# A change to a kernel

A Trainium2 kernel in raw Bass. Each change is traced through the code before it is run; then its result is given, and at the end why.

## The inputs

From the reference program:

~~~python
D_MODEL = 1024
BATCH = 1
SEQ = 1024
DEPTH = 1
PLE_DIM = 256
EPS = 1e-6
HG_HEADS = 4
HG_DK = 128
HG_DV = 128
HG_WIDTH = HG_HEADS * HG_DK
HG_CHUNK = 64
RET_HEADS = 4
RET_DK = 128
RET_DV = 256
RET_QK_WIDTH = RET_HEADS * RET_DK
RET_V_WIDTH = RET_HEADS * RET_DV
RET_CHUNK = 128
ROPE_BASE = 10000.0
IN_SPLITS = [HG_WIDTH, HG_WIDTH, HG_WIDTH, HG_WIDTH,
             RET_QK_WIDTH, RET_QK_WIDTH, RET_V_WIDTH, RET_V_WIDTH,
             D_MODEL, D_MODEL]
IN_TOTAL = sum(IN_SPLITS)
N_GROUPS = 4
EXPERTS_PER_GROUP = 8
N_EXPERTS = N_GROUPS * EXPERTS_PER_GROUP
TOP_K_IN_GROUP = 2
D_EXPERT = 256
kernel_name = 'hybrid_hgrn2_retention_hmoe_block'
_drawn_inputs = setup_inputs
def setup_inputs(seed: int = 0) -> dict:
    key = jax.random.key(seed)
    ks = jax.random.split(key, 24)
    f32 = jnp.float32
    def nrm(k, shape, fan):
        return jax.random.normal(k, shape, f32) * (fan ** -0.5)
    def gain(k, shape):
        return 1.0 + 0.02 * jax.random.normal(k, shape, f32)
    return {
        'x': jax.random.normal(ks[0], (BATCH, SEQ, D_MODEL), f32),
        'p': jax.random.normal(ks[1], (DEPTH, BATCH, SEQ, PLE_DIM), f32),
        'mix_norm': gain(ks[2], (DEPTH, D_MODEL)),
        'w_in': nrm(ks[3], (DEPTH, D_MODEL, IN_TOTAL), D_MODEL),
        'hg_lb_logits': 0.5 * jax.random.normal(ks[4], (DEPTH + 1, HG_WIDTH), f32),
        'hg_norm': gain(ks[5], (DEPTH, HG_DV)),
        'ret_norm': gain(ks[6], (DEPTH, RET_DV)),
        'w_branch_a': nrm(ks[7], (DEPTH, HG_WIDTH, D_MODEL), HG_WIDTH),
        'w_branch_b': nrm(ks[8], (DEPTH, RET_V_WIDTH, D_MODEL), RET_V_WIDTH),
        'w_out': nrm(ks[9], (DEPTH, D_MODEL, D_MODEL), D_MODEL),
        'ffn_norm': gain(ks[10], (DEPTH, D_MODEL)),
        'w_router_group': nrm(ks[11], (DEPTH, D_MODEL, N_GROUPS), D_MODEL),
        'b_router_group': 0.01 * jax.random.normal(ks[12], (DEPTH, N_GROUPS), f32),
        'w_router_expert': nrm(ks[13], (DEPTH, D_MODEL, N_EXPERTS), D_MODEL),
        'b_router_expert': 0.01 * jax.random.normal(ks[14], (DEPTH, N_EXPERTS), f32),
        'w_expert_gate': nrm(ks[15], (DEPTH, N_EXPERTS, D_MODEL, D_EXPERT), D_MODEL),
        'w_expert_up': nrm(ks[16], (DEPTH, N_EXPERTS, D_MODEL, D_EXPERT), D_MODEL),
        'w_expert_down': nrm(ks[17], (DEPTH, N_EXPERTS, D_EXPERT, D_MODEL), D_EXPERT),
        'ple_norm': gain(ks[18], (DEPTH, D_MODEL)),
        'w_ple_gate': nrm(ks[19], (DEPTH, D_MODEL, D_MODEL), D_MODEL),
        'w_ple_proj': nrm(ks[20], (DEPTH, PLE_DIM, D_MODEL), PLE_DIM),
        'final_norm': gain(ks[21], (D_MODEL,)),
    }
def setup_inputs(seed=0):
    import zlib
    import numpy as np
    out = dict(_drawn_inputs(seed))
    spreads = {}
    factors = {'hg_norm': 10.97,
     'ret_norm': 11.892,
     'b_router_group': 6.343,
     'b_router_expert': 14.468,
     'ple_norm': 64.0,
     'final_norm': 7.563,
     'ffn_norm': 3.167}
    for name, (base, spread) in spreads.items():
        noise = np.random.default_rng([zlib.crc32(name.encode()), seed]).standard_normal(out[name].shape)
        drawn = base * np.exp(spread * noise) if base else spread * noise
        out[name] = __import__('jax').numpy.asarray(drawn.astype(out[name].dtype))
    for name, factor in factors.items():
        out[name] = (out[name] * factor).astype(out[name].dtype)
    return out
~~~

## The kernel

This version passes the check below. Parts that the changes do not touch are left out, as marked.

~~~python
from contextlib import ExitStack
import numpy as np
import concourse.bass as bass
import concourse.mybir as mybir
F32 = mybir.dt.float32
F32R = mybir.dt.float32r
I32 = mybir.dt.int32
ALU = mybir.AluOpType
ACT = mybir.ActivationFunctionType
AX = mybir.AxisListType
P = 128
S = 1024
D = 1024
KT = D // P
TT = S // P
HALF = 512
EPS = 1e-6
HG_HEADS, HG_DK, HG_DV = 4, 128, 128
HG_CHUNK = 64
HG_NC = S // HG_CHUNK
RET_HEADS, RET_DK, RET_DV = 4, 128, 256
HG_W = HG_HEADS * HG_DV
RET_QK = RET_HEADS * RET_DK
RET_V = RET_HEADS * RET_DV
VW = HG_W + RET_V
HQ, HF, HI, HGATE = 0, HG_W, 2 * HG_W, 3 * HG_W
RQ = 4 * HG_W
RK = RQ + RET_QK
RV = RK + RET_QK
RGATE = RV + RET_V
GA = RGATE + RET_V
GB = GA + D
# ... lines 33 to 36 left out
DE = 256
PAIRS = 2 * S
OVER = (PAIRS - 1) // P
# ... lines 40 to 44 left out
CHUNKS = 3 * EXPERTS
# ... lines 46 to 50 left out
class Steps:
    def __init__(self, eng, sem, base=0):
        self.eng, self.sem, self.base, self.n = eng, sem, base, 0
    def add(self, ins):
# ... lines 55 to 57 left out
    def wait(self, n=None):
        self.eng.wait_ge(self.sem, self.base + (self.n if n is None else n))
# ... lines 60 to 62 left out
def over(eng, n, body):
    body(0)
    if n > 2:
        with eng.Fori(1, n - 1) as i:
            body(i)
    if n > 1:
        body(n - 1)
def at(i, n):
    return isinstance(i, int) and i == n
def first(i):
    return at(i, 0)
def bc(ap, dim, n):
    a = ap.unsqueeze(dim)
    shape = list(a.shape)
    shape[dim] = n
    return a.to_broadcast(shape)
class Memory:
# ... lines 80 to 85 left out
    def __init__(self, nc, stage):
        self.nc, self.stage, self.ctx = nc, stage, ExitStack()
# ... lines 88 to 91 left out
    def sb(self, name, shape, dt=F32):
        return self.ctx.enter_context(self.nc.sbuf_tensor(f"{self.stage}_{name}", shape, dt))
    def ps(self, name, shape):
        return self.ctx.enter_context(self.nc.psum_tensor(f"{self.stage}_{name}", shape, F32))
    def sem(self, name):
        self.sems.append(self.nc.alloc_semaphore(f"{self.stage}_{name}"))
# ... lines 98 to 193 stand in the diff
        nc.tensor.matmul(out, sh, mh, start=(k == 0), stop=False)
        nc.tensor.matmul(out, sh, ml, start=False, stop=False)
# ... lines 196 to 207 stand in the diff
        return (raw or m.sb(name + "_raw", [P, 2, kt, w]), m.sb(name + "_hi", [P, 2, kt, w], F32R),
                m.sb(name + "_lo", [P, 2, kt, w], F32R))
    def ask(self, sp, blocks, sources, loaded):
        sp.wait_ge(self.lo_ok, blocks)
        for u in range(2):
            sp.dma_start(self.raw[:, u], sources[u]).then_inc(loaded[u], 16)
    def load(self, sp, i, u, src, kt=KT):
        if first(i) and self.asked:
            return
        if not first(i):
            sp.wait_ge(self.lo_ok, 2 * i - 1 + u)
        sp.dma_start(self.raw[:, u, 0:kt], src).then_inc(self.loaded[u], 16)
    def split_hi(self, act, i, u, kt=KT):
        act.wait_ge(self.loaded[u], 16 * i + 16)
        if not first(i):
            act.wait_ge(self.used, self.per * (2 * i - 1 + u))
        self.nc.scalar.copy(self.hi[:, u, 0:kt], self.raw[:, u, 0:kt]).then_inc(self.hi_ok, 1)
    def split_lo(self, dve, i, u, kt=KT):
# ... lines 226 to 314 stand in the diff
    return [w_in[:, :, c:c + P] for c in cols]
def project_block(nc, pe, ring, kept, i, u, sums, per_done, then=None):
    pe.wait_ge(ring.lo_ok, 2 * i + u + 1)
    for half in range(2):
        cols = slice(half * HALF, (half + 1) * HALF)
        mm = three_passes(nc, sums[:, half, :],
                          [(ring.hi[:, u, k, :], ring.lo[:, u, k, :], kept["hT_hi"][:, k, cols],
                            kept["hT_lo"][:, k, cols]) for k in range(KT)])
    mm.then_inc(per_done, 1)
def hgrn_heads(nc, dram, kept):
    NL = len(LEVELS)
    with Memory(nc, "hgrn") as m:
        ga, gb_, gc = m.sb("sig_z", [P, S]), m.sb("sig_minus_z", [P, S]), m.sb("sig_q", [P, S])
        q, k, b = m.sb("q", [P, S]), m.sb("k", [P, S]), m.sb("b", [P, S])
        X = m.sb("scaled", [P, 3, S])
# ... lines 330 to 341 left out
        sums = m.ps("sums", [P, 2, 2, HALF])
        pairs = m.ps("pairs", [P, 2, TT, HG_CHUNK])
        kv = m.ps("kv", [P, 4, P])
        outs = m.ps("outs", [P, 4, HG_DV])
        consts, bound_d, bound, zeroed = m.sem("consts"), m.sem("bound_d"), m.sem("bound"), m.sem("zeroed")
        projected = m.sem("projected")
# ... lines 348 to 350 left out
        paired, masked = m.sem("paired"), m.sem("masked")
        since, tail_sub, tail = m.sem("since"), m.sem("tail_sub"), m.sem("tail")
        q_in_ok, k_out_ok = m.sem("q_in_ok"), m.sem("k_out_ok")
        k_turned, k_tok_ok = m.sem("k_turned"), m.sem("k_tok_ok")
# ... lines 355 to 361 stand in the diff
        block = m.block()
        @block.sync
        def _(sp):
            sp.dma_start(masks[:], dram["hg_masks"]).then_inc(consts, 16)
            sp.dma_start(reset[:], dram["hg_reset"]).then_inc(consts, 16)
            sp.dma_start(logits[:], dram["hg_lb_logits"]).then_inc(consts, 16)
# ... lines 368 to 370 left out
            ring.ask(sp, 2 * HG_HEADS, first_weights(dram, "reten"), kept["asked"]["reten"])
        @block.gpsimd
        def _(pool):
            def head(i):
                if not first(i):
                    pool.wait_ge(out_ok, 2 * i)
                nc.gpsimd.tensor_copy(v[:], values[:, :, bass.ds(i * HG_DV, HG_DV)]).then_inc(v_ok, 1)
# ... lines 378 to 385 stand in the diff
            act.wait_ge(bound, 2)
            def level(i, l):
                act.wait_ge(sub, 2 * NL * i + 2 * l + 2)
                nc.scalar.activation(X[:, l % 3, :], X[:, l % 3, :], ACT.Exp).then_inc(expd, 1)
            def gates(i):
                if not first(i):
# ... lines 392 to 394 left out
                act.wait_ge(projected, 2 * i + 1)
                nc.scalar.activation(ga[:], sums[:, 1].rearrange("p a b -> p (a b)"), ACT.Sigmoid).then_inc(sig, 1)
                nc.scalar.activation(gb_[:], sums[:, 1].rearrange("p a b -> p (a b)"), ACT.Sigmoid,
                                     scale=-1.0).then_inc(sig, 1)
                act.wait_ge(sig, 4 * i + 1)
                nc.scalar.activation(ga[:], ga[:], ACT.Ln, bias=lb[:, 1, bass.ds(i, 1)],
                                     scale=lb[:, 2, bass.ds(i, 1)]).then_inc(sig, 1)
# ... lines 402 to 407 left out
                act.wait_ge(projected, 2 * i + 2)
                nc.scalar.activation(gc[:], sums[:, 0].rearrange("p a b -> p (a b)"), ACT.Sigmoid).then_inc(sig, 1)
            gates(0)
            def head(i):
                def keys(half):
                    act.wait_ge(k_turned, 2 * i + half + 1)
                    nc.scalar.copy(k_tok[:, 4 * half:4 * half + 4, :], kv[:]).then_inc(k_tok_ok, 1)
# ... lines 415 to 426 left out
                for half in range(2):
                    act.wait_ge(out_ok, 2 * i + half + 1)
                    nc.scalar.copy(values[:, 4 * half:4 * half + 4, bass.ds(i * HG_DV, HG_DV)],
                                   outs[:]).then_inc(out_stored, 1)
            over(act, HG_HEADS, head)
        @block.vector
        def _(dve):
# ... lines 434 to 441 stand in the diff
            dve.wait_ge(bound, 2)
            def halves(t, h):
                v = t.rearrange("p (n two h) -> p n two h", two=2, h=h)
                return v[:, :, 0, :], v[:, :, 1, :]
            def exponents(l):
# ... lines 447 to 450 left out
                nc.vector.tensor_tensor(x_upper, upper, ref, ALU.subtract).then_inc(sub, 1)
                nc.vector.tensor_tensor(x_lower, ref, lower, ALU.subtract).then_inc(sub, 1)
            def gated(i):
                dve.wait_ge(sig, 4 * i + 2)
                nc.vector.tensor_scalar(k[:], gb_[:], lb[:, 2, bass.ds(i, 1)], None, ALU.mult).then_inc(qk, 1)
                dve.wait_ge(sig, 4 * i + 3)
                nc.vector.tensor_tensor_scan(b[:], reset[:], ga[:], 0.0, ALU.mult, ALU.add).then_inc(qk, 1)
# ... lines 458 to 461 left out
                nc.vector.tensor_tensor(ga[:].rearrange("p (n c) -> p n c", c=HG_CHUNK),
                                        bv[:, :, HG_CHUNK - 1:HG_CHUNK].to_broadcast([P, HG_NC, HG_CHUNK]), bv,
                                        ALU.subtract).then_inc(tail_sub, 1)
                dve.wait_ge(sig, 4 * i + 4)
                nc.vector.tensor_tensor(q[:], sums[:, 0].rearrange("p a b -> p (a b)"), gc[:], ALU.mult).then_inc(qk, 1)
            gated(0)
            def head(i):
                dve.wait_ge(qk, 3 * i + 3)
                def products(l):
                    h = LEVELS[l]
                    x_lower, x_upper = halves(X[:, l % 3, :], h)
                    dve.wait_ge(expd, NL * i + l + 1)
                    nc.vector.tensor_tensor(x_upper, x_upper, halves(q[:], h)[1], ALU.mult).then_inc(mul, 1)
                    nc.vector.tensor_tensor(x_lower, x_lower, halves(k[:], h)[0], ALU.mult).then_inc(mul, 1)
                def mask(n):
# ... lines 477 to 481 left out
                    nc.vector.copy_predicated(scores[:], bc(masks[:, l, :], 1, TT), pairs[:, n % 2]).then_inc(masked, 1)
                def states(g):
                    dve.wait_ge(kv_ok, 2 * i + g + 1)
                    for c in range(8 * g, min(8 * g + 8, SU)):
                        if c:
                            dve.wait_ge(state_ok, SU * i + c)
                        nc.vector.scalar_tensor_tensor(
                            out=state[:, c + 1, :], in0=state[:, c, :],
                            scalar=ends[:, c:c + 1],
                            in1=(kv, outs)[c % 2][:, (c // 2) % 4, :], op0=ALU.mult, op1=ALU.add).then_inc(state_ok, 1)
# ... lines 492 to 528 left out
        def _(pe):
# ... lines 530 to 539 left out
            def head(i):
                def pair(n):
# ... lines 542 to 618 left out
def retention_heads(nc, dram, kept):
    NC = TT
    with Memory(nc, "reten") as m:
        raw = m.sb("raw", [P, 2, S])
# ... lines 623 to 634 left out
        sums = m.ps("sums", [P, 2, 2, HALF])
        keys_ps = m.ps("keys", [P, 4, P])
        pairs = m.ps("pairs", [P, 4, P])
        kv = m.ps("kv", [P, 2, RET_DV])
        outs = m.ps("outs", [P, 2, RET_DV])
        consts, zeroed = m.sem("consts"), m.sem("zeroed")
        projected, copied, swap_ok = m.sem("projected"), m.sem("copied"), m.sem("swap_ok")
# ... lines 642 to 646 left out
        ring = Ring(nc, m, KT, P, projected, slots=kept["weight_slots"], asked=kept["asked"]["reten"])
        values, ident = kept["values"], kept["ident"]
        w_in = dram["w_in"].rearrange("(k p) c -> p k c", p=P)
        SU = NC - 1
        H = P // 2
        block = m.block()
        @block.sync
        def _(sp):
# ... lines 655 to 669 left out
        def _(pool):
            def head(i):
                if not first(i):
                    pool.wait_ge(out_ok, 4 * i)
                nc.gpsimd.tensor_copy(v[:], values[:, :, bass.ds(HG_W + i * RET_DV, RET_DV)]).then_inc(v_ok, 1)
            over(pool, RET_HEADS, head)
        @block.scalar
        def _(act):
# ... lines 678 to 680 left out
            def head(i):
# ... lines 682 to 691 left out
                def keys(half):
                    act.wait_ge(consts, 16 * 6)
                    act.wait_ge(k_turned, 2 * i + half + 1)
                    nc.scalar.activation(k_tok[:, 4 * half:4 * half + 4, :], keys_ps[:], ACT.Copy,
                                         scale=to_state[:, bass.ds(i, 1)]).then_inc(k_tok_ok, 1)
# ... lines 697 to 810 left out
def gate_heads(nc, dram, kept):
    NJ = VW // P
    HG_PAIRS = HG_W // (2 * P)
    HEADS = HG_HEADS + RET_HEADS
    with Memory(nc, "gate") as m:
        values, y_hi, y_lo, ident = kept["values"], kept["y_hi"], kept["y_lo"], kept["ident"]
        sq = m.sb("sq", [P, VW])
        mean, root, rstd = (m.sb(n, [P, TT, HEADS]) for n in ("mean", "root", "rstd"))
        hg_gain, ret_gain = m.sb("hg_gain", [P, 1]), m.sb("ret_gain", [P, 2])
        scaled = m.sb("scaled", [P, TT, P])
# ... lines 821 to 823 left out
        turned = m.ps("turned", [P, 2, TT, P])
        consts = m.sem("consts")
        squared, reduced = m.sem("squared"), m.sem("reduced")
        means, rooted, rstd_ok = m.sem("means"), m.sem("rooted"), m.sem("rstd_ok")
        projected, scaled_ok, turned_ok = m.sem("projected"), m.sem("scaled_ok"), m.sem("turned_ok")
        silu_ok, y_ok, hi_ok, lo_ok = m.sem("silu_ok"), m.sem("y_ok"), m.sem("hi_ok"), m.sem("lo_ok")
        ring = Ring(nc, m, KT, P, projected, slots=kept["weight_slots"], asked=kept["asked"]["gate"])
        w_in = dram["w_in"].rearrange("(k p) c -> p k c", p=P)
        block = m.block()
# ... lines 833 to 846 left out
            def pair(i):
                for u in range(2):
                    col = HGATE + (2 * i + u) * P if is_hg(i) else RGATE + (2 * i + u - HG_W // P) * P
                    ring.load(sp, i, u, w_in[:, :, bass.ds(col, P)])
# ... lines 851 to 900 left out
            def scale(i, u):
                t = 2 * i + u
                if not (first(i) and u == 0):
                    dve.wait_ge(turned_ok, t)
                head = bass.ds(t, 1) if is_hg(i) else bass.ds(i - HG_PAIRS + HG_HEADS, 1)
                nc.vector.tensor_tensor(scaled[:], values[:, :, bass.ds(t * P, P)],
                                        rstd[:, :, head].to_broadcast([P, TT, P]), ALU.mult).then_inc(scaled_ok, 1)
# ... lines 908 to 947 left out
    def __init__(self, nc, start):
        self.nc, self.start = nc, start
    def at(self, name, kib, shape, dt=F32):
        return self.nc.alloc_sbuf_tensor_at(f"two_{name}", shape, dt, offset=self.start + int(kib * 1024))
    def pair(self, name, kib, shape):
        return self.at(name + "_raw", kib, shape), self.at(name + "_lo", kib, shape, F32R)
class ExpertRing:
    def __init__(self, nc, m, board):
        self.nc = nc
        self.slots = [board.pair(f"chunk{n}", kib, [P, CHUNK]) for n, kib in enumerate(RAW_AT)]
        self.his = [board.at(f"hi{n}", kib, [P, CHUNK], F32R) for n, kib in enumerate(HI_AT)]
        self.landed = [m.sem(f"landed{n}") for n in range(SLOTS)]
        self.hi_ok, self.lo_ok, self.used = m.sem("ring_hi_ok"), m.sem("ring_lo_ok"), m.sem("ring_used")
# ... lines 961 to 976 left out
    def low(self, n):
        return self.slots[n % SLOTS][1]
    def high(self, n):
        return self.his[n % HI_SLOTS]
    def load(self, sp, dram, n):
        if n >= SLOTS:
            sp.wait_ge(self.used, n - SLOTS + 1)
        c = self.chunk_at(n)
        sp.dma_start(self.raw(n)[:], dram["w_e"][c * P:(c + 1) * P, :]).then_inc(self.landed[n % SLOTS], 16)
    def wait_landed(self, eng, n):
        eng.wait_ge(self.landed[n % SLOTS], 16 * (n // SLOTS) + 16)
    def split_hi(self, act, n):
        self.wait_landed(act, n)
        if n >= HI_SLOTS:
            act.wait_ge(self.used, n - HI_SLOTS + 1)
        self.nc.scalar.copy(self.high(n)[:], self.raw(n)[:]).then_inc(self.hi_ok, 1)
    def split_lo(self, dve, n):
        dve.wait_ge(self.hi_ok, n + 1)
        self.nc.vector.tensor_tensor(self.low(n)[:], self.raw(n)[:], self.high(n)[:].bitcast(F32),
                                     ALU.subtract).then_inc(self.lo_ok, 1)
def second_part(nc, dram, kept, out):
    KA, KB = HG_W // P, RET_V // P
    R = GROUPS + EXPERTS
    T, G, E, N = TT, GROUPS, EXPERTS, PER_GROUP
    KD = DE // P
    KP = PLE // P
    last = KT - 1
    with Memory(nc, "two") as m:
        board = Board(nc, kept["start"])
        ident = kept["ident"]
        m.sb("room", [P, int(ROOM * 256)])
        banks = m.ps("banks", [P, 8, HALF])
# ... lines 1009 to 1014 left out
        ring = Ring(nc, m, KT, P, multiplied, per=2, slots=kept["weight_slots"], asked=kept["merge_asked"])
        w_in = dram["w_in"].rearrange("(k p) c -> p k c", p=P)
# ... lines 1017 to 1027 left out
        x_in = [m.sem(f"x_in{t}") for t in range(TT)]
# ... lines 1029 to 1031 left out
        whole = board.at("whole", 72, [P, 2, KT, P])
        rows = board.at("rows", 80, [P, 2, D])
        sq = board.at("sq", 136, [P, D])
        gain_row = board.at("gain_row", 140, [P, D])
# ... lines 1036 to 1039 left out
        either, since = board.at("either", 145.8125, [P, T, E]), board.at("since", 146.8125, [P, T - 1, E])
# ... lines 1041 to 1054 left out
        dst, tok = board.at("dst", 203.78125, [P, E], I32), board.at("tok", 203.90625, [P, E], I32)
# ... lines 1056 to 1064 left out
        stat = board.at("stat", 205.5, [P, 8, T])
        ple_gain = board.at("ple_gain", 205.75, [P, KT])
        consts, late_consts = m.sem("consts"), m.sem("late_consts")
        gained_r = m.sem("gained_r")
        turned_ok, copied, routed = m.sem("turned_ok"), m.sem("copied"), m.sem("routed")
        summed, mean_ok, rooted, rstd_ok = m.sem("summed"), m.sem("mean_ok"), m.sem("rooted"), m.sem("rstd_ok")
# ... lines 1071 to 1079 left out
        hT_hi, hT_lo = board.at("hT2_hi", 42, [P, 2, KD, P], F32R), board.at("hT2_lo", 44, [P, 2, KD, P], F32R)
# ... lines 1081 to 1085 left out
        hT_hi_ok, hT_lo_ok, y_ok = m.sem("hT_hi_ok"), m.sem("hT_lo_ok"), m.sem("y_ok")
# ... lines 1087 to 1111 left out
        rows_in, stored = [m.sem(f"rows_in{u}") for u in range(2)], [m.sem(f"stored{u}") for u in range(2)]
# ... lines 1113 to 1117 left out
        block = m.block()
        def slot(c, n):
            return 2 * c + n // 2, n % 2
        def products(c, n, half):
            return 8 * c + 2 * n + half + 1
# ... lines 1123 to 1194 left out
            def statistics(t):
                dve.wait_ge(summed, 2 * t + 2)
                V.tensor_scalar(stat[:, 2, t:t + 1], stat[:, 0, t:t + 1], stat[:, 1, t:t + 1], EPS,
                                ALU.add, ALU.add).then_inc(mean_ok, 1)
                dve.wait_ge(rooted, t + 1)
                V.reciprocal(stat[:, 4, t:t + 1], stat[:, 3, t:t + 1]).then_inc(rstd_ok, 1)
# ... lines 1201 to 1394 left out
            def low(t):
                dve.wait_ge(t_hi_ok, t + 1)
                V.tensor_tensor(t_lo[:, t % 2].rearrange("p k t -> p (k t)"), banks_at(0, 2),
                                t_hi[:, t % 2].bitcast(F32).rearrange("p k t -> p (k t)"), ALU.subtract).then_inc(t_lo_ok, 1)
# ... lines 1399 to 1441 left out
            def load(c, n):
                i, u = slot(c, n)
                src = [w_in[:, :, bass.ds(GA + c * P, P)], w_in[:, :, bass.ds(GB + c * P, P)],
                       w_a[:, :, bass.ds(c * P, P)], w_b[:, :, bass.ds(c * P, P)]][n]
                ring.load(sp, i, u, src, kts[n])
# ... lines 1447 to 1569 left out
            def square(t, half):
                act.wait_ge(evicted, 8 + t + 1 if half else 4 + t // 2 + 1)
                if t or half:
                    act.wait_ge(summed, 2 * t + half)
                cols = slice(half * HALF, (half + 1) * HALF)
                A.activation(sq[:, cols], x2[:, t, cols], ACT.Square, scale=D ** -0.5,
                             accum_out=stat[:, half, t:t + 1]).then_inc(summed, 1)
            def copy(t, part):
                act.wait_ge(turned_ok, 2 * t + part + 1)
                if t >= 2:
                    act.wait_ge(routed, t - 1)
                A.copy(whole[:, t % 2, 4 * part:4 * part + 4, :], banks[:, part, :].rearrange("p (k t) -> p k t", t=P)
                       ).then_inc(copied, 1)
# ... lines 1583 to 1604 left out
            def store(e):
                act.wait_ge(chunks.used, chunks.place_of(e, 2) + 1)
                if e >= YS:
                    act.wait_ge(scattered[e % YS], 16 * (e // YS))
                for half in range(2):
                    A.copy(y[:, e % YS, half * HALF:(half + 1) * HALF], banks[:, 5 + half, :]).then_inc(y_ok, 1)
# ... lines 1611 to 1665 left out
            def high(t):
                act.wait_ge(turned3, t + 1)
                if t >= 2:
                    act.wait_ge(gate_mm, 2 * t - 2)
                A.copy(t_hi[:, t % 2].rearrange("p k t -> p (k t)"), banks_at(0, 2)).then_inc(t_hi_ok, 1)
# ... lines 1671 to 1757 left out
        def _(pe):
            def tile(c):
# ... lines 1760 to 1769 left out
                for n, (j0, kt) in enumerate(((0, KA), (KA, KB))):
# ... lines 1771 to 1774 left out
                    for half in range(2):
                        sums = banks[:, 4 + 2 * n + half, :].rearrange("p (a b) -> p a b", b=P)
# ... lines 1777 to 1782 left out
            def project(n, t, sums, waits=False):
                for k in range(KT):
# ... lines 1785 to 1788 left out
                    hi, lo = (a[:, k, t * P:(t + 1) * P] for a in (m_hi, m_lo))
# ... lines 1790 to 1806 left out
            def turn(t, part):
# ... lines 1808 to 1840 left out
            def slots(a, b):
# ... lines 1842 to 1870 left out
            def gate_up(u, part, hi, lo):
                sums = banks[:, 2 + u, :]
                for j in range(KT // 2):
                    k = part * KT // 2 + j
                    cols = slice(j * 2 * DE, (j + 1) * 2 * DE)
# ... lines 1876 to 1883 left out
            def down(u, hi, lo):
                for half in range(2):
                    parts = []
                    for k in range(KD):
                        cols = slice(k * D + half * HALF, k * D + (half + 1) * HALF)
# ... lines 1889 to 1906 left out
            for e in range(EXPERTS):
# ... lines 1908 to 1919 left out
                if e:
                    pe.wait_ge(hT_lo_ok, e)
                turn_h(e % 2).then_inc(h_turned, 1)
            last_down(EXPERTS - 1)
            def over_slots():
                pe.wait_ge(over_placed, marks["over"])
# ... lines 1926 to 1930 left out
            def spill(j):
# ... lines 1932 to 1934 left out
                pe.wait_ge(o["w_lo"], 3 * j + 3)
# ... lines 1936 to 1940 left out
                pe.wait_ge(o["hT_lo"], j + 1)
                down(0, chunks.his[2], chunks.low(95)).then_inc(chunks.used, 1)
                pe.wait_ge(o["y"], 2 * j + 2)
            further(pe, over_slots, spill)
            def proj(t):
# ... lines 1946 to 1950 left out
                for half in range(2):
                    cols = slice(half * HALF, (half + 1) * HALF)
# ... lines 1953 to 1963 left out
            def gate_half(t, half):
                u, cols = t % 2, slice(half * HALF, (half + 1) * HALF)
                sums = banks[:, 2 + half, :]
# ... lines 1967 to 1987 left out
def shape_constants():
# ... lines 1989 to 2002 left out
    scale = RET_DK ** -0.5
# ... lines 2004 to 2016 left out
def build(nc, dram, out):
    dram = dict(dram)
    Memory.sems.clear()
# ... lines 2020 to 2022 left out
    with Memory(nc, "kept") as top:
        kept = {"ident": top.sb("ident", [P, P])}
        with Memory(nc, "mix") as mix:
            kept["start"] = nc.sbuf_base
            kept["hT_hi"] = mix.sb("hT_hi", [P, KT, S], F32R)
            kept["hT_lo"] = mix.sb("hT_lo", [P, KT, S], F32R)
            kept["weight_slots"] = Ring.slots(mix, KT, P, "w")
            kept["asked"] = {stage: [mix.sem(f"{stage}_asked{u}") for u in range(2)]
                             for stage in ("hgrn", "reten", "gate")}
            kept["merge_asked"] = [nc.alloc_semaphore(f"merge_asked{u}") for u in range(2)]
# ... lines 2033 to 2043 stand in the diff
            kept["y_lo"] = mix.sb("y_lo", [P, VW // P, S], F32R)
            gate_heads(nc, dram, kept)
            Memory.recycle(nc)
            second_part(nc, dram, kept, out)
def layout(x, p, mix_norm, w_in, hg_lb_logits, hg_norm, ret_norm, w_branch_a, w_branch_b, w_out,
           ffn_norm, w_router_group, b_router_group, w_router_expert, b_router_expert,
           w_expert_gate, w_expert_up, w_expert_down, ple_norm, w_ple_gate, w_ple_proj, final_norm):
    def turned(v):
        return np.ascontiguousarray(np.asarray(v).reshape(-1, P).T)
    def chunks(gate, up, down, finals):
        both = np.stack([gate, up], axis=2).reshape(EXPERTS, 2, KT // 2, P, 2 * DE).transpose(0, 1, 3, 2, 4)
        ends = down.reshape(EXPERTS, 1, DE // P, P, D).transpose(0, 1, 3, 2, 4)
        both, ends = both.reshape(EXPERTS, 2, P, CHUNK), ends.reshape(EXPERTS, 1, P, CHUNK)
        finals = [f.reshape(2, P, D).transpose(1, 0, 2).reshape(P, CHUNK) for f in finals]
        return np.concatenate([np.concatenate([both, ends], axis=1).reshape(CHUNKS * P, CHUNK), *finals])
    a = {
        "x": x.reshape(S, D), "w_in": w_in[0],
        "w_a": w_branch_a[0], "w_b": w_branch_b[0], "w_out": w_out[0],
        "w_rg": w_router_group[0], "w_re": w_router_expert[0], "b_rg": b_router_group, "b_re": b_router_expert,
# ... lines 2063 to 2069 stand in the diff
    a.update(shape_constants())
    return {n: np.ascontiguousarray(v) for n, v in a.items()}
def kernel(**inputs):
    from concourse import bacc
    from concourse.bass_utils import run_bass_kernel_spmd
    arrays = layout(**{n: np.asarray(v) for n, v in inputs.items()})
    nc = bacc.Bacc("TRN2", target_bir_lowering=False, num_devices=1)
    dram = {n: nc.dram_tensor(n, a.shape, mybir.dt.from_np(a.dtype), kind="ExternalInput").ap()
            for n, a in arrays.items()}
# ... lines 2079 to 2082 left out
~~~

## The check

Each version is built for the chip and then run in the instruction-level simulator with its race detector on. The run must end, and the outputs must be finite and agree with the reference within bounds. A version can fail by a data race, a semaphore race, a deadlock, NaN or inf, wrong values, a read of memory that it has not written, or a refusal by the build. The simulator fills memory that was never written with NaN and refuses most reads of bytes that still belong to an earlier tile.

## Change 1, to the kernel above

~~~diff
--- before.py
+++ after.py
@@ -98,96 +98,6 @@
         return self.sems[-1]
     def block(self):
         return self.ctx.enter_context(self.nc.Block())
-def normalise_input(nc, dram, kept):
-    with Memory(nc, "norm") as m:
-        xt = m.sb("xt", [P, TT, D])
-        sq = m.sb("sq", [P, D])
-        stat = m.sb("stat", [P, 4, TT])
-        gain = m.sb("gain", [P, KT])
-        whole = m.sb("whole", [P, 2, KT, P])
-        turned = m.ps("turned", [P, 2, KT, P])
-        loaded = [m.sem(f"loaded{t}") for t in range(TT)]
-        consts = m.sem("consts")
-        summed, mean, rooted, rstd = m.sem("summed"), m.sem("mean"), m.sem("rooted"), m.sem("rstd")
-        scaled, turned_ok, gained = m.sem("scaled"), m.sem("turned_ok"), m.sem("gained")
-        hi_ok, lo_ok = m.sem("hi_ok"), m.sem("lo_ok")
-        block = m.block()
-        @block.sync
-        def _(sp):
-            for t in range(TT):
-                sp.dma_start(xt[:, t, :], dram["x"][t * P:(t + 1) * P, :]).then_inc(loaded[t], 16)
-            sp.dma_start(gain[:], dram["mix_norm"]).then_inc(consts, 16)
-            sp.dma_start(kept["ident"][:], dram["ident"]).then_inc(consts, 16)
-            for u in range(2):
-                src = dram["w_in"].rearrange("(k p) c -> p k c", p=P)[:, :, HI + u * 256:HI + (u + 1) * 256]
-                sp.dma_start(kept["value_raw"][:, u], src).then_inc(kept["value_asked"][u], 16)
-        @block.scalar
-        def _(act):
-            def statistics(part):
-                tiles = range(part * TT // 2, (part + 1) * TT // 2)
-                for t in tiles:
-                    act.wait_ge(loaded[t], 16)
-                    if t:
-                        act.wait_ge(summed, t)
-                    nc.scalar.activation(sq[:], xt[:, t, :], ACT.Square,
-                                         accum_out=stat[:, 0, t:t + 1]).then_inc(summed, 1)
-                act.wait_ge(mean, part + 1)
-                nc.scalar.activation(stat[:, 2, tiles[0]:tiles[-1] + 1], stat[:, 1, tiles[0]:tiles[-1] + 1],
-                                     ACT.Sqrt).then_inc(rooted, 1)
-                act.wait_ge(rstd, part + 1)
-            def hi(t, u):
-                act.wait_ge(gained, t + 1)
-                nc.scalar.copy(kept["hT_hi"][:, :, bass.ds(t * P, P)], whole[:, u, :, :]).then_inc(hi_ok, 1)
-            for t in range(TT):
-                if t % (TT // 2) == 0:
-                    statistics(t // (TT // 2))
-                nc.scalar.activation(xt[:, t, :], xt[:, t, :], ACT.Copy, scale=stat[:, 3, t:t + 1]).then_inc(scaled, 1)
-                if t >= 1:
-                    hi(t - 1, (t - 1) % 2)
-            hi(TT - 1, (TT - 1) % 2)
-        @block.tensor
-        def _(pe):
-            pe.wait_ge(consts, 32)
-            def pair(i):
-                for u in range(2):
-                    t = 2 * i + u
-                    pe.wait_ge(scaled, t + 1)
-                    if not first(i):
-                        pe.wait_ge(gained, t - 1)
-                    for k in range(KT):
-                        mm = nc.tensor.transpose(turned[:, u, k, :], xt[:, t, k * P:(k + 1) * P], kept["ident"][:])
-                    mm.then_inc(turned_ok, 1)
-            for i in range(TT // 2):
-                pair(i)
-        @block.vector
-        def _(dve):
-            def statistics(part):
-                tiles = slice(part * TT // 2, (part + 1) * TT // 2)
-                dve.wait_ge(summed, (part + 1) * TT // 2)
-                nc.vector.tensor_scalar(stat[:, 1, tiles], stat[:, 0, tiles], 1.0 / D, EPS,
-                                        ALU.mult, ALU.add).then_inc(mean, 1)
-                dve.wait_ge(rooted, part + 1)
-                nc.vector.reciprocal(stat[:, 3, tiles], stat[:, 2, tiles]).then_inc(rstd, 1)
-            statistics(0)
-            dve.wait_ge(consts, 32)
-            def scale(t, u):
-                dve.wait_ge(turned_ok, t + 1)
-                if t >= 2:
-                    dve.wait_ge(lo_ok, t - 1)
-                nc.vector.tensor_tensor(whole[:, u, :, :], turned[:, u, :, :], bc(gain[:], 2, P),
-                                        ALU.mult).then_inc(gained, 1)
-            def lo(t, u):
-                dve.wait_ge(hi_ok, t + 1)
-                nc.vector.tensor_tensor(kept["hT_lo"][:, :, t * P:(t + 1) * P], whole[:, u, :, :],
-                                        kept["hT_hi"][:, :, t * P:(t + 1) * P].bitcast(F32),
-                                        ALU.subtract).then_inc(lo_ok, 1)
-            scale(0, 0)
-            for t in range(TT):
-                if t == 2:
-                    statistics(1)
-                if t + 1 < TT:
-                    scale(t + 1, (t + 1) % 2)
-                lo(t, t % 2)
 def three_passes(nc, out, parts):
     n = len(parts)
     for k, (sh, sl, mh, ml) in enumerate(parts):
@@ -196,12 +106,12 @@
         mm = nc.tensor.matmul(out, sl, mh, start=False, stop=(k == n - 1))
     return mm
 class Ring:
-    def __init__(self, nc, m, kt, w, used, per=1, name="w", slots=None, asked=None):
+    def __init__(self, nc, m, kt, w, used, per=1, name="w", slots=None, asked=None, split=None):
         self.nc = nc
         self.raw, self.hi, self.lo = slots or Ring.slots(m, kt, w, name)
         self.asked = asked is not None
         self.loaded = asked or [m.sem(f"{name}_loaded{u}") for u in range(2)]
-        self.hi_ok, self.lo_ok = m.sem(name + "_hi_ok"), m.sem(name + "_lo_ok")
+        self.hi_ok, self.lo_ok = split or (m.sem(name + "_hi_ok"), m.sem(name + "_lo_ok"))
         self.used, self.per = used, per
     @staticmethod
     def slots(m, kt, w, name, raw=None):
@@ -226,89 +136,202 @@
         dve.wait_ge(self.hi_ok, 2 * i + u + 1)
         self.nc.vector.tensor_tensor(self.lo[:, u, 0:kt], self.raw[:, u, 0:kt],
                                      self.hi[:, u, 0:kt].bitcast(F32), ALU.subtract).then_inc(self.lo_ok, 1)
-def tokens_out(nc, m, src_hi, src_lo, w_dram, runs, store, act_banks, also=None, slots=None, asked=None):
-    W = 256
-    BANKS = TT // 2
-    sums = m.ps("sums", [P, 2, BANKS, 2, W])
-    full = m.sem("full")
-    stored = {True: m.sem("stored_act"), False: m.sem("stored_dve")}
-    dve_banks = [b for b in range(BANKS) if b not in act_banks]
-    ring = Ring(nc, m, KT, W, full, BANKS, slots=slots, asked=asked)
-    pairs = sum(n for n, _ in runs)
-    w_dram = w_dram.rearrange("(k p) c -> p k c", p=P)
-    block = m.block()
-    @block.sync
-    def _(sp):
-        done = 0
-        for n, col in runs:
-            if done == 0:
-                def pair(i, col=col):
-                    for u in range(2):
-                        ring.load(sp, i, u, w_dram[:, :, bass.ds(col + (2 * i + u) * W, W)])
-                    if also is not None and first(i):
-                        also[0](sp)
-                over(sp, n, pair)
-            else:
-                with sp.Fori(done, done + n) as i:
-                    for u in range(2):
-                        ring.load(sp, i, u, w_dram[:, :, bass.ds(col + (2 * (i - done) + u) * W, W)])
-            done += n
-    def drain(eng, i, u, banks, mine):
-        for b in banks:
-            eng.wait_ge(full, (2 * i + u) * BANKS + b + 1)
-            store(eng, b, (2 * i + u) * W, sums[:, u, b]).then_inc(stored[mine], 1)
-    @block.scalar
-    def _(act):
-        ring.split_hi(act, 0, 0)
-        def pair(i):
-            ring.split_hi(act, i, 1)
-            drain(act, i, 0, act_banks, True)
-            if not at(i, pairs - 1):
-                ring.split_hi(act, i + 1, 0)
-            drain(act, i, 1, act_banks, True)
-        over(act, pairs, pair)
-    @block.vector
-    def _(dve):
-        ring.split_lo(dve, 0, 0)
-        def pair(i):
-            ring.split_lo(dve, i, 1)
-            if also is not None and also[2] and first(i):
-                dve.wait_ge(also[1], also[2])
-            drain(dve, i, 0, dve_banks, False)
-            if not at(i, pairs - 1):
-                ring.split_lo(dve, i + 1, 0)
-            drain(dve, i, 1, dve_banks, False)
-        over(dve, pairs, pair)
-    @block.tensor
-    def _(pe):
-        def pair(i):
+def normalised_values(nc, dram, kept):
+    W, BLOCKS, QUARTERS = 512, (HI, RV, RV + 512), 4
+    KQ = KT // QUARTERS
+    with Memory(nc, "vals") as m:
+        values, hT_hi, hT_lo, ident = kept["values"], kept["hT_hi"], kept["hT_lo"], kept["ident"]
+        ring_raw, ring_hi, ring_lo = kept["weight_slots"]
+        w_hi = m.sb("w_hi", [P, 2, KT, W], F32R)
+        start = nc.sbuf_base
+        w_raw = m.sb("w_raw", [P, 2, KT, W])
+        w_lo = nc.alloc_sbuf_tensor_at("vals_w_lo", [P, 2, KT, W], F32R, offset=start)
+        gain_row = m.sb("gain_row", [P, D])
+        stat = m.sb("stat", [P, 4, TT])
+        turned = m.ps("turned", [P, 2, KT, P])
+        sums = m.ps("sums", [P, 4, W])
+        x_in = [m.sem(f"x_in{t}") for t in range(TT)]
+        w_in = [m.sem(f"w_in{n}") for n in range(QUARTERS)]
+        consts = m.sem("consts")
+        summed, mean_ok, rooted, rstd_ok = m.sem("summed"), m.sem("mean_ok"), m.sem("rooted"), m.sem("rstd_ok")
+        scaled, turned_ok, hT_hi_ok, hT_lo_ok = m.sem("scaled"), m.sem("turned_ok"), m.sem("hT_hi_ok"), m.sem("hT_lo_ok")
+        w_hi_ok, w_lo_ok, full = m.sem("w_hi_ok"), m.sem("w_lo_ok"), m.sem("full")
+        stored = [m.sem("stored_act"), m.sem("stored_dve")]
+        block = m.block()
+        def x(t):
+            return values[:, t, HG_W:VW]
+        def quarter(n):
+            return slice(n * KQ, (n + 1) * KQ)
+        def group(b, t):
+            return b * TT + t
+        def store_before(eng, g):
+            if g >= 4:
+                eng.wait_ge(stored[g % 2], (g - 4) // 2 + 1)
+        @block.sync
+        def _(sp):
+            def load_x(t):
+                sp.dma_start(x(t), dram["x"][t * P:(t + 1) * P, :]).then_inc(x_in[t], 16)
+            def load_w(b, n):
+                src = dram["w_in"].rearrange("(k p) c -> p k c", p=P)[:, quarter(n), BLOCKS[b]:BLOCKS[b] + W]
+                sp.dma_start(w_raw[:, b % 2, quarter(n), :], src).then_inc(w_in[n], 16)
+            load_x(0)
+            sp.dma_start(gain_row[:], dram["mix_norm_row"].to_broadcast([P, D])).then_inc(consts, 16)
+            sp.dma_start(ident[:], dram["ident"]).then_inc(consts, 16)
+            load_w(0, 0)
+            load_x(1)
+            for n in range(1, QUARTERS):
+                load_w(0, n)
+            for t in range(2, TT):
+                load_x(t)
+            for n in range(QUARTERS):
+                load_w(1, n)
+            sp.wait_ge(summed, TT)
+            for u, src in enumerate(first_weights(dram, "hgrn")):
+                sp.dma_start(ring_raw[:, u], src).then_inc(kept["asked"]["hgrn"][u], 16)
+            sp.wait_ge(full, TT)
+            for n in range(QUARTERS):
+                load_w(2, n)
+        @block.scalar
+        def _(act):
+            def weights(b, n):
+                act.wait_ge(w_in[n], 16 * (b + 1))
+                if b == 2:
+                    act.wait_ge(full, TT)
+                nc.scalar.copy(w_hi[:, b % 2, quarter(n), :], w_raw[:, b % 2, quarter(n), :]).then_inc(w_hi_ok, 1)
+            def square(t):
+                act.wait_ge(x_in[t], 16)
+                if t:
+                    act.wait_ge(summed, t)
+                nc.scalar.activation(ring_raw[:, 0].rearrange("p k c -> p (k c)"), x(t), ACT.Square,
+                                     accum_out=stat[:, 0, t:t + 1]).then_inc(summed, 1)
+            def root(t):
+                act.wait_ge(mean_ok, t + 1)
+                nc.scalar.activation(stat[:, 2, t:t + 1], stat[:, 1, t:t + 1], ACT.Sqrt).then_inc(rooted, 1)
+            def high(t):
+                for half in range(2):
+                    act.wait_ge(turned_ok, 2 * t + half + 1)
+                    ks = slice(4 * half, 4 * half + 4)
+                    nc.scalar.copy(hT_hi[:, ks, t * P:(t + 1) * P], turned[:, t % 2, ks, :]).then_inc(hT_hi_ok, 1)
+            def store(b, t):
+                act.wait_ge(full, group(b, t) + 1)
+                col = b * W
+                nc.scalar.copy(values[:, t, col:col + W], sums[:, group(b, t) % 4, :]).then_inc(stored[0], 1)
+            square(0)
+            root(0)
+            weights(0, 0)
+            high(0)
+            weights(0, 1)
+            square(1)
+            root(1)
+            weights(0, 2)
+            weights(0, 3)
+            high(1)
+            for t in range(TT):
+                if t + 2 < TT:
+                    square(t + 2)
+                    root(t + 2)
+                    high(t + 2)
+                if t >= 4:
+                    weights(1, t - 4)
+                if t % 2 == 0:
+                    store(0, t)
+            act.wait_ge(summed, TT)
             for u in range(2):
-                pe.wait_ge(ring.lo_ok, 2 * i + u + 1)
-                for tt in range(TT):
-                    b = tt // 2
-                    if not first(i) and tt % 2 == 0:
-                        mine = b in act_banks
-                        banks = act_banks if mine else dve_banks
-                        pe.wait_ge(stored[mine], (2 * i - 2 + u) * len(banks) + banks.index(b) + 1)
-                    mm = three_passes(nc, sums[:, u, b, tt % 2, :],
-                                      [(src_hi[:, k, tt * P:(tt + 1) * P], src_lo[:, k, tt * P:(tt + 1) * P],
-                                        ring.hi[:, u, k, :], ring.lo[:, u, k, :]) for k in range(KT)])
-                    if tt % 2 == 1:
-                        mm.then_inc(full, 1)
-        over(pe, pairs, pair)
-def project_values(nc, dram, kept):
-    with Memory(nc, "vals") as m:
-        values = kept["values"]
-        def store(eng, b, col, psum):
-            dst = values[:, 2 * b:2 * b + 2, bass.ds(col, 256)]
-            if eng.engine == nc.scalar.engine:
-                return nc.scalar.copy(dst, psum)
-            return nc.vector.tensor_copy(dst, psum)
-        def ask(sp):
-            for u, src in enumerate(first_weights(dram, "hgrn")):
-                sp.dma_start(kept["weight_slots"][0][:, u], src).then_inc(kept["asked"]["hgrn"][u], 16)
-        tokens_out(nc, m, kept["hT_hi"], kept["hT_lo"], dram["w_in"], [(1, HI), (2, RV)], store, [0, 2], (ask, None, 0),
-                   Ring.slots(m, KT, 256, "w", kept["value_raw"]), kept["value_asked"])
+                act.wait_ge(kept["asked"]["hgrn"][u], 16)
+                nc.scalar.copy(ring_hi[:, u], ring_raw[:, u]).then_inc(kept["hgrn_split"][0], 1)
+            for t in range(0, TT, 2):
+                store(1, t)
+                weights(2, t // 2)
+            for t in range(0, TT, 2):
+                store(2, t)
+        @block.vector
+        def _(dve):
+            def weights(b, n):
+                dve.wait_ge(w_hi_ok, 4 * b + n + 1)
+                raw = w_raw[:, b % 2, quarter(n), :]
+                nc.vector.tensor_tensor(w_lo[:, b % 2, quarter(n), :], raw, w_hi[:, b % 2, quarter(n), :].bitcast(F32),
+                                        ALU.subtract).then_inc(w_lo_ok, 1)
+            def scale(t):
+                dve.wait_ge(summed, t + 1)
+                nc.vector.tensor_scalar(stat[:, 1, t:t + 1], stat[:, 0, t:t + 1], 1.0 / D, EPS,
+                                        ALU.mult, ALU.add).then_inc(mean_ok, 1)
+                dve.wait_ge(rooted, t + 1)
+                nc.vector.reciprocal(stat[:, 3, t:t + 1], stat[:, 2, t:t + 1]).then_inc(rstd_ok, 1)
+                dve.wait_ge(rstd_ok, t + 1)
+                for half in range(2):
+                    cols = slice(half * HALF, (half + 1) * HALF)
+                    nc.vector.scalar_tensor_tensor(out=x(t)[:, cols], in0=x(t)[:, cols], scalar=stat[:, 3, t:t + 1],
+                                                   in1=gain_row[:, cols], op0=ALU.mult, op1=ALU.mult).then_inc(scaled, 1)
+            def low(t):
+                for half in range(2):
+                    dve.wait_ge(hT_hi_ok, 2 * t + half + 1)
+                    ks = slice(4 * half, 4 * half + 4)
+                    nc.vector.tensor_tensor(hT_lo[:, ks, t * P:(t + 1) * P], turned[:, t % 2, ks, :],
+                                            hT_hi[:, ks, t * P:(t + 1) * P].bitcast(F32), ALU.subtract).then_inc(hT_lo_ok, 1)
+            def store(b, t):
+                dve.wait_ge(full, group(b, t) + 1)
+                col = b * W
+                nc.vector.tensor_copy(values[:, t, col:col + W], sums[:, group(b, t) % 4, :]).then_inc(stored[1], 1)
+            dve.wait_ge(consts, 32)
+            scale(0)
+            weights(0, 0)
+            low(0)
+            weights(0, 1)
+            scale(1)
+            weights(0, 2)
+            weights(0, 3)
+            low(1)
+            for t in range(TT):
+                if t + 2 < TT:
+                    scale(t + 2)
+                    low(t + 2)
+                if t >= 4:
+                    weights(1, t - 4)
+                if t % 2:
+                    store(0, t)
+            for u in range(2):
+                dve.wait_ge(kept["hgrn_split"][0], u + 1)
+                nc.vector.tensor_tensor(ring_lo[:, u], ring_raw[:, u], ring_hi[:, u].bitcast(F32),
+                                        ALU.subtract).then_inc(kept["hgrn_split"][1], 1)
+            for t in range(1, TT, 2):
+                weights(2, t // 2)
+                store(1, t)
+            for t in range(1, TT, 2):
+                store(2, t)
+        @block.tensor
+        def _(pe):
+            def turn(t):
+                for half in range(2):
+                    pe.wait_ge(scaled, 2 * t + half + 1)
+                    if t >= 2:
+                        pe.wait_ge(hT_lo_ok, 2 * (t - 2) + half + 1)
+                    for k in range(4 * half, 4 * half + 4):
+                        mm = nc.tensor.transpose(turned[:, t % 2, k, :], x(t)[:, k * P:(k + 1) * P], ident[:])
+                    mm.then_inc(turned_ok, 1)
+            def products(b, t):
+                g = group(b, t)
+                store_before(pe, g)
+                for k in range(KT):
+                    if k % 4 == 0 and b == 0:
+                        pe.wait_ge(hT_lo_ok, 2 * t + k // 4 + 1)
+                    if k % KQ == 0 and t == 0:
+                        pe.wait_ge(w_lo_ok, 4 * b + k // KQ + 1)
+                    sh, sl = hT_hi[:, k, t * P:(t + 1) * P], hT_lo[:, k, t * P:(t + 1) * P]
+                    wh, wl = w_hi[:, b % 2, k, :], w_lo[:, b % 2, k, :]
+                    nc.tensor.matmul(sums[:, g % 4, :], sh, wh, start=(k == 0), stop=False)
+                    nc.tensor.matmul(sums[:, g % 4, :], sh, wl, start=False, stop=False)
+                    mm = nc.tensor.matmul(sums[:, g % 4, :], sl, wh, start=False, stop=(k == KT - 1))
+                mm.then_inc(full, 1)
+            pe.wait_ge(consts, 32)
+            turn(0)
+            turn(1)
+            for t in range(TT):
+                products(0, t)
+                if t + 2 < TT:
+                    turn(t + 2)
+            for b in (1, 2):
+                for t in range(TT):
+                    products(b, t)
 def first_weights(dram, stage):
     w_in = dram["w_in"].rearrange("(k p) c -> p k c", p=P)
     cols = {"hgrn": (HF, HQ), "reten": (RQ, RK), "gate": (HGATE, HGATE + P), "merge": (GA, GB)}[stage]
@@ -355,7 +378,8 @@
         kv_ok, state_ok = m.sem("kv_ok"), m.sem("state_ok")
         out_ok, out_stored = m.sem("out_ok"), m.sem("out_stored")
         v_ok, ends_ok = m.sem("v_ok"), m.sem("ends_ok")
-        ring = Ring(nc, m, KT, P, projected, slots=kept["weight_slots"], asked=kept["asked"]["hgrn"])
+        ring = Ring(nc, m, KT, P, projected, slots=kept["weight_slots"], asked=kept["asked"]["hgrn"],
+                    split=kept["hgrn_split"])
         values, ident = kept["values"], kept["ident"]
         w_in = dram["w_in"].rearrange("(k p) c -> p k c", p=P)
         SU = 15
@@ -378,8 +402,6 @@
             over(pool, HG_HEADS, head)
         @block.scalar
         def _(act):
-            ring.split_hi(act, 0, 0)
-            ring.split_hi(act, 0, 1)
             act.wait_ge(bound_d, 1)
             nc.scalar.activation(lb[:, 1, :], lb[:, 0, :], ACT.Sigmoid).then_inc(bound, 1)
             nc.scalar.activation(lb[:, 2, :], lb[:, 0, :], ACT.Sigmoid, scale=-1.0).then_inc(bound, 1)
@@ -434,8 +456,6 @@
             nc.vector.memset(scores[:], 0.0).then_inc(zeroed, 1)
             nc.vector.memset(state[:, 0, :], 0.0).then_inc(zeroed, 1)
             nc.vector.memset(lb[:, 3, :], 0.0).then_inc(zeroed, 1)
-            ring.split_lo(dve, 0, 0)
-            ring.split_lo(dve, 0, 1)
             dve.wait_ge(consts, 48)
             nc.vector.tensor_tensor(lb[:, 0, :], logits[:, 0, :], logits[:, 1, :], ALU.subtract).then_inc(bound_d, 1)
             dve.wait_ge(zeroed, 3)
@@ -2033,11 +2053,8 @@
             kept["asked"]["merge"] = kept["merge_asked"]
             with Memory(nc, "heads") as heads:
                 kept["values"] = heads.sb("values", [P, TT, VW])
-                with Memory(nc, "first") as early:
-                    kept["value_raw"] = early.sb("raw", [P, 2, KT, 256])
-                    kept["value_asked"] = [early.sem(f"asked{u}") for u in range(2)]
-                    normalise_input(nc, dram, kept)
-                    project_values(nc, dram, kept)
+                kept["hgrn_split"] = [mix.sem("hgrn_split_hi"), mix.sem("hgrn_split_lo")]
+                normalised_values(nc, dram, kept)
                 hgrn_heads(nc, dram, kept)
                 retention_heads(nc, dram, kept)
             kept["y_hi"] = mix.sb("y_hi", [P, TT, VW], F32R)
@@ -2063,7 +2080,7 @@
         "w_e": chunks(w_expert_gate[0], w_expert_up[0], w_expert_down[0],
                       [w_ple_proj[0], p.reshape(S, PLE).T] + [w_ple_gate[0][2 * P * n:2 * P * (n + 1)] for n in range(KT // 2)]),
         "final_norm": final_norm.reshape(1, D), "ffn_norm": ffn_norm.reshape(1, D), "ffn_norm_col": turned(ffn_norm),
-        "mix_norm": turned(mix_norm), "ple_norm": turned(ple_norm),
+        "mix_norm_row": mix_norm.reshape(1, D), "ple_norm": turned(ple_norm),
         "hg_norm": turned(hg_norm), "ret_norm": turned(ret_norm),
         "hg_lb_logits": hg_lb_logits.reshape(2, HG_HEADS, P).transpose(2, 0, 1),
     }
~~~

### Trace

1. The diff in order.
   - `normalise_input` goes: its sems, `gain`, `whole`, `turned` and the `mix_norm` load.
   - `Ring.__init__` gains `split`, replacing `hi_ok`/`lo_ok`.
   - `tokens_out` and `project_values` go. `normalised_values` arrives with `w_hi`, `w_raw`, an overlaid `w_lo`, `gain_row`, `stat`, PSUM `turned` and `sums`, and sems `x_in`, `w_in`, `summed`, `stored` and others.
   - `hgrn_heads` takes `split=kept["hgrn_split"]` and loses its two `split_hi(0, u)` and two `split_lo(0, u)` calls.
   - `build` drops `value_raw` and `value_asked` and creates `hgrn_split`.
   - `layout` replaces `mix_norm` with `mix_norm_row`, shape (1, D).

2. Space. In bytes per partition: ident 512, hT pair 65536, weight slots 3 x 8192 = 24576, values 8 x 1536 x 4 = 49152, w_hi 32768, w_raw 32768, gain_row 4096, stat 128. The sum is 209536. The Trainium skill's SBUF page gives about 208 KiB usable, so about 3,300 remain. Lines 2020 to 2022 are left out, but `ple_gain` at 205.75 KiB past `start` already sits higher in the passing code. PSUM: `turned` is 2 x 8 x 128 x 4 = 8 KiB, four banks, and `sums` is four more; eight exactly.

3. Does the overlay of `w_lo` on `w_raw` lose data? `start = nc.sbuf_base` is taken just before `w_raw`, so both cover the same bytes. `weights` on the vector engine reads raw and hi and writes lo element for element at the same addresses. The scalar engine's read of raw is ended by `dve.wait_ge(w_hi_ok, 4 * b + n + 1)`. The reload of slot 0 for b=2 follows `sp.wait_ge(full, TT)`, and full=8 means every block-0 product has finished with slot 0. The bytes are safe in that respect.

4. `x(t)` is `values[:, t, 512:1536]`. Squares read it after `x_in[t]` reaches 16, `scale` rewrites it after `summed`, and `turn` reads it after `scaled`. Stores of b=1 write columns 512 to 1023, and of b=2, 1024 to 1535. The first is `store(1, 0)`, after full=9; all turns precede product (1, 0) on the tensor engine, whose matmuls complete in order. Block 0 stores touch only columns 0 to 511. No overlap.

5. PSUM banks. A half of `turned` is 4 x 128 x 4 = 2 KiB, one bank. `turn(2)` half 0 waits `hT_lo_ok` >= 1, set by `low(0)` half 0, itself after the scalar copy through `hT_hi_ok`. For `sums`, g=4 waits stored[0] >= 1, g=5 waits stored[1] >= 1, and g=23 waits stored[1] >= 10, with the stores in the same order on each engine. Group 19 is odd store number 10, as counted from 1. Banks are handed over correctly.

6. Could the queues lock? Scalar: square 0, root 0, weights(0,0), high 0, weights(0,1), square 1. Vector: scale 0, weights(0,0), low 0, weights(0,1), scale 1. Each waits on something earlier in the other queue. `high(2)` needs `turn(2)`, which follows products (0,0), which needs w_lo_ok 4 and hT_lo_ok 2, both in the vector prefix. At the far end, vector `weights(2, 0)` precedes `store(1, 1)`. It needs scalar `weights(2, 0)`, which follows `store(1, 0)` at full=9. Product (1,0) is g=8, needing stored[0] >= 3 and w_lo_ok 5 to 8, all issued earlier. Product (1,5) is g=13, needing stored[1] >= 5, which `store(1, 1)` supplies. No cycle.

7. The `ring_raw` scratch: squares write `ring_raw[:, 0]`, 1024 elements, serialised by `summed`. The load of hgrn weights waits `summed` >= 8. The hi copy waits `asked`, and the lo subtract waits `hgrn_split[0]`. In hgrn, `project_block` waits lo_ok 1 and 2, already 2 in the shared semaphore. `ring.load` at i=1 waits 1 and 2, and split_hi(1, 0) waits `used` >= 1. The removed hgrn splits are all replaced.

8. Now `w_in`. The loads are `sp.dma_start(w_raw[:, b % 2, quarter(n), :], src).then_inc(w_in[n], 16)`, so quarter n of blocks 0, 1 and 2 share one semaphore. The readers do `act.wait_ge(w_in[n], 16 * (b + 1))`: 16, 32, 48. Is load (0, n) known to be complete before load (1, n) is issued? The sync queue holds load_x(0), gain, ident, load_w(0,0), load_x(1), load_w(0,1..3), load_x(2..7), load_w(1,0..3), and the first wait is `sp.wait_ge(summed, TT)`, after them. Nothing stands between (0, n) and (1, n).

9. Does a queue order their completions? The DMA page says completion is not FIFO per issuing engine, and that two DMAs in flight sharing one semaphore let a wait pass early, because the later one's engine increments fill the count. For n=3: load (0,3) might have given 12 increments and load (1,3) four, making 16 while part of block 0 has not landed. `weights(0, 3)` would then copy raw bytes still being written. The wait for 16 can therefore be met by different increments.

10. Is the third load ordered either? `sp.wait_ge(full, TT)` covers products (0, 0..7). These depend on w_lo_ok 1 to 4 and on stores up to g=3, with the turns. They do not depend on `weights(1, n)`, which is where w_in[n] >= 32 is observed. So load (2, n) can also be in flight with (1, n): a wait for 32 has the same doubt. By contrast `x_in` has one semaphore per tile, `Ring.load` waits `lo_ok` before reusing `loaded[u]`, and `consts` is waited only at its full 32.

11. Remaining places. `mix_norm_row` is (1, 1024), broadcast over partitions by a DMA source, which may repeat. `scalar_tensor_tensor` takes two SBUF tensors from partition 0 with a [P, 1] scalar; legal, and `rstd_ok` is awaited. In-place x uses the same addresses. Whether omitted lines use `tokens_out` or `mix_norm` cannot be seen.

12. Weighing: space, banks, queue order and values close. The shared `w_in[n]`, with three loads and intermediate waits at 16 and 32, does not. It is the first place met, at the early weight splits, and is a semaphore fault before it is a data one. The doubt is whether the detector credits two DMAs of one queue with completion order, which the Trainium skill denies. The forecast is a semaphore race on `w_in`.

Verdict before the run: it fails with a semaphore race (chance of passing: 22 in 100).

### Result

The version failed with a semaphore race.

~~~text
SemaphoreRace: Activation (I-86) waits for semaphore $118 vals_w_in0 >= 16, which can be met by SP (I-56) (incremented it to 16) and also by SP (I-67) (incremented it to 32): on hardware the wait may pass after either.
~~~

## Trying a fix

Steps 8 to 10 found it: I-86 is `weights(0, 0)` waiting for 16 on `vals_w_in0`, I-56 is `load_w(0, 0)`, I-67 `load_w(1, 0)`. Each reload must follow the preceding block's counted wait, which `w_hi_ok` proves; waiting inside `load_w` covers all quarters.

~~~diff
--- before.py
+++ after.py
@@ -173,4 +173,6 @@
                 sp.dma_start(x(t), dram["x"][t * P:(t + 1) * P, :]).then_inc(x_in[t], 16)
             def load_w(b, n):
+                if b:
+                    sp.wait_ge(w_hi_ok, 4 * (b - 1) + n + 1)
                 src = dram["w_in"].rearrange("(k p) c -> p k c", p=P)[:, quarter(n), BLOCKS[b]:BLOCKS[b] + W]
                 sp.dma_start(w_raw[:, b % 2, quarter(n), :], src).then_inc(w_in[n], 16)
~~~

The copy counted by `w_hi_ok` follows the wait on `w_in[n]`, so blocks 1 and 2 now increment only after the waits for 16 and 32. No semaphore or space is added. A cycle is the new risk, but the awaited splits need only loads already queued: all x tiles precede block 1, and block 1 precedes block 2. A hidden fault in left-out lines remains possible. Chance of passing: 84 in 100.

The patched version passed the check.

The run confirms that the semaphore race is gone and that no cycle or other fault followed, though not on a chip. The wait cures the fault and gives up having two blocks' loads of one quarter in flight together; `load_w(1, 0)` may still be in flight with the later quarters of block 0. "Each reload must follow the preceding block's counted wait" is too strong: a separate semaphore for each block and quarter would also do. For `load_w(2, 0)` the new wait repeats an order already there.

## Why change 1 failed

For a wait for at least a count, an increment that it did not count is safe if ordered after the wait, or after the increments that it counted. The message applies that rule; queue order gives neither. The Trainium skill's DMA page reports stale data from a shared semaphore on trn2, so on a chip the split could read stale bytes. Before the change, the value loads after the first pair went through `Ring.load`, whose wait on `lo_ok` protected `loaded[u]`.

The trace in hindsight. Steps 8 and 9 decided it: no wait between the two loads, and no completion order from the queue.

Step 10 is false in part: "They do not depend on `weights(1, n)`". For n=0 they do. On the scalar queue `weights(1, 0)` comes at t=4, before `high(7)` at t=5, and product (0, 7) needs `low(7)`, which needs `high(7)`. So `load_w(2, 0)` is ordered after the wait for 32 on its semaphore. For n=1, 2 and 3 the doubt stands: those splits follow `high(7)`. The message names only the wait for 16. The patched version removes this second doubt too, through the wait with b=2.

The doubt in step 12, whether the detector credits a queue with completion order, is settled for the increments of these two loads on `vals_w_in0`: it does not. Steps 2, 7 and 11 rested in part on left-out lines; the passing run, which differs only in the added wait, bears out their conclusions.

To carry over. When a change gives one DMA semaphore to several loads and a wait counts only some of them, check that each load it does not count is ordered after that wait, or after the increments that it counts; program order on the sync queue gives neither. A wait for the full total, as on `consts`, needs no order between the loads.
